# A change to a kernel

A Trainium2 kernel in raw Bass. Each change is traced through the code before it is run; then its result is given, and at the end why.

## The inputs

From the reference program:

~~~python
D_MODEL = 1024
BATCH = 1
SEQ = 256
DEPTH = 2
CHUNK = 64
D_MIX = D_MODEL
D_SSM = D_MIX // 2
SSM_GROUP_DIM = 16
SSM_GROUPS = D_SSM // SSM_GROUP_DIM
SSM_STATE = 64
D_ATTN = D_MIX - D_SSM
HEAD_DIM = 64
N_HEADS = D_ATTN // HEAD_DIM
N_KV_HEADS = 2
GQA_GROUP = N_HEADS // N_KV_HEADS
WINDOW = 128
WINDOW_CHUNKS = WINDOW // CHUNK
D_IN = D_SSM + D_ATTN + 2 * N_KV_HEADS * HEAD_DIM
D_FF = 2816
N_EXPERTS = 8
TOP_K = 2
D_FF_EXPERT = 3584
MOE_BLOCK = 128
N_DENSE = (DEPTH + 1) // 2
N_MOE = DEPTH // 2
RMS_EPS = 1e-6
NEG_INF = -1e30
kernel_name = "hybrid_s5_swa_sink_moe_adaln_trunk"
~~~

The reference program's inputs, by name, type and shape:

~~~text
x: float32 [1, 256, 1024]
c: float32 [1, 1024]
norm_mix_g: float32 [2, 1024]
norm_ffn_g: float32 [2, 1024]
w_ada: float32 [2, 1024, 6144]
b_ada: float32 [2, 6144]
w_in: float32 [2, 1024, 1280]
ssm_lam_re: float32 [2, 32, 64]
ssm_lam_im: float32 [2, 32, 64]
ssm_b_re: float32 [2, 32, 64, 16]
ssm_b_im: float32 [2, 32, 64, 16]
ssm_c_re: float32 [2, 32, 16, 64]
ssm_c_im: float32 [2, 32, 16, 64]
ssm_d: float32 [2, 512]
ssm_log_step: float32 [2, 32]
ssm_w_glu: float32 [2, 512, 512]
attn_sinks: float32 [2, 8]
out_norm_ssm_g: float32 [2, 512]
out_norm_attn_g: float32 [2, 512]
w_out: float32 [2, 1024, 1024]
ffn_w_gate: float32 [1, 1024, 2816]
ffn_w_up: float32 [1, 1024, 2816]
ffn_w_down: float32 [1, 2816, 1024]
moe_w_router: float32 [1, 1024, 8]
moe_w_gate: float32 [1, 8, 1024, 3584]
moe_w_up: float32 [1, 8, 1024, 3584]
moe_w_down: float32 [1, 8, 3584, 1024]
final_norm_g: float32 [1024]
~~~

## The kernel

This version passes the check below. Parts that the changes do not touch are left out, as marked.

~~~python
import math
from contextlib import ExitStack
import concourse.bass as bass
from concourse import mybir
F32 = mybir.dt.float32
F32R = mybir.dt.float32r
I32 = mybir.dt.int32
ALU = mybir.AluOpType
ACT = mybir.ActivationFunctionType
AX = mybir.AxisListType.X
P = 128
D = 1024
KC = D // P
T = 256
TT = T // P
DEPTH = 2
D_SSM, GROUP, STATE = 512, 16, 64
UT = D_SSM // P
PAIRS = (D_SSM // GROUP) * STATE // P
GT = P // GROUP
HD, HEADS, KVH = 64, 8, 2
HPK = HEADS // KVH
CH = 64
NCH = T // CH
D_FF = 2816
FT = D_FF // P
E, F_E = 8, 3584
FE_T = F_E // P
FG = F_E // 512
# ... lines 30 to 37 left out
SLOTS = 7
UNIT = 1024
SPLITS = 4
PER_JOB = 4 * FG + FE_T // 2
UPJ = 2 * PER_JOB
# ... lines 43 to 55 left out
SH_M, SC_M, G_M, SH_F, SC_F, G_F = range(6)
def build(nc, x, small, prm, bc, cst, w_ada, b_ada, w_in, w_glu, w_out, w_gate, w_up, w_down,
          moe_gate, moe_up, moe_down, final_g, out):
    with ExitStack() as ctx:
        sem = lambda name: ctx.enter_context(nc.semaphore(name))
        at = [(nc.sbuf_base + 63) // 64 * 64]
        def place(name, shape, dt=F32, offset=None):
            size = 4
            for n in shape[1:]:
                size *= n
            if offset is None:
                offset = at[0]
                at[0] += (size + 63) // 64 * 64
            return nc.alloc_sbuf_tensor_at(name, shape, dt, offset=offset)
# ... lines 70 to 73 left out
        ring = place("ring", [P, SLOTS, 2048])
        r_split = region(4 * 8192)
        r_tab = region(32768)
        r_blk = region(32768)
        xs = place("xs", [P, TT, D])
        xn = place("xn", [P, TT, D])
        r_hT = region(8192)
# ... lines 81 to 104 left out
        yT = place("yT", [P, 2 * UT, T], offset=r_split)
        uT = place("uT", [P, UT, T], offset=r_split + 8192)
        sig = place("sig", [P, UT, T], offset=r_split + 8192)
        qT = place("qT", [P, HPK, T], offset=r_split + 12288)
        kz = place("kz", [P, KVH, T], offset=r_split + 16384)
        vt = place("vt", [P, 3, P], offset=r_split + 18432)
        rot_a = place("rot_a", [P, 2, T], offset=r_split + 20480)
        rot_b = place("rot_b", [P, 2, T], offset=r_split + 22528)
        st_t = [place("st_t0", [P, 2, T], offset=r_split + 28672), place("st_t1", [P, 2, T])]
        bcs = place("bcs", [P, 4, 256], offset=r_split + 24576)
        resid = place("resid", [P, 2, 512], offset=r_split + 20480)
        tab_s = place("tab_s", [P, PAIRS, P], offset=r_split + 24576)
        tab_t = [place("tab_t0", [P, PAIRS, P], offset=r_split), xn[:].rearrange("p t (q n) -> p (t q) n", n=P)]
        cos_t = place("cos_t", [P, PAIRS, T], offset=r_tab)
        sin_t = place("sin_t", [P, PAIRS, T], offset=r_tab + 16384)
        b_re = place("b_re", [P, PAIRS, P], offset=r_blk)
        b_im = place("b_im", [P, PAIRS, P], offset=r_blk + 8192)
        c_re = place("c_re", [P, PAIRS, P], offset=r_blk + 16384)
        c_im = place("c_im", [P, PAIRS, P], offset=r_blk + 24576)
        z = xn[:, :, :].rearrange("p t (c n) -> p (t c) n", n=512)
        z_re = [z[:, 2 * b, :].rearrange("p (q n) -> p q n", q=2) for b in range(2)]
        z_im = [z[:, 2 * b + 1, :].rearrange("p (q n) -> p q n", q=2) for b in range(2)]
        sc = xn[:, :, :].rearrange("p t (h n) -> p t h n", h=HEADS)
# ... lines 128 to 133 stand in the diff
        w_lo = [place(f"w_lo{i}", [P, UNIT], F32R, offset=r_split + 8192 * i + 4096) for i in range(SPLITS)]
        e_act = place("e_act", [P, F_E], offset=r_tab)
        eT_hi = place("eT_hi", [P, FE_T, P], F32R, offset=r_tab + 14336)
        eT_lo = place("eT_lo", [P, FE_T, P], F32R, offset=r_tab + 28672)
        hg = place("hg", [P, KC, P], offset=r_tab + 43008)
        hg_hi = place("hg_hi", [P, KC, P], F32R, offset=r_tab + 47104)
        hg_lo = place("hg_lo", [P, KC, P], F32R, offset=r_tab + 51200)
# ... lines 141 to 164 left out
        ps = ctx.enter_context(nc.psum_tensor("ps", [P, 8, 512], F32))
# ... lines 166 to 177 left out
        mask_ch = const("mask_ch")
# ... lines 179 to 181 left out
        loaded = [sem(f"slot{i}_loaded") for i in range(SLOTS)]
        c_in, params_in, const_in, x_in, bc_in, gbias_in, fg_in, stored = (
            sem(n) for n in ("c_in", "params_in", "const_in", "x_in", "bc_in", "gbias_in", "fg_in", "stored"))
        c_silu, c_spread = sem("c_silu"), sem("c_spread")
        mod_psum, mod_taken, mod_summed, mod_mix, mod_ffn = (
            sem(n) for n in ("mod_psum", "mod_taken", "mod_summed", "mod_mix", "mod_ffn"))
        x_updated, squares, variance, deviation, normed = (
            sem(n) for n in ("x_updated", "squares", "variance", "deviation", "normed"))
        turned, hT_dve, hT_act = sem("turned"), sem("hT_dve"), sem("hT_act")
        projected, proj_out = sem("projected"), sem("proj_out")
        sv_step, sv_angle, sv_trig, sv_ready = (sem(n) for n in ("sv_step", "sv_angle", "sv_trig", "sv_ready"))
        table0, table0_sin, table0_cos, table1 = (sem(n) for n in ("table0", "table0_sin", "table0_cos", "table1"))
        matrices, bu_psum, bu_used, scanned, rotated = (
            sem(n) for n in ("matrices", "bu_psum", "bu_used", "scanned", "rotated"))
        y_psum, y_skip, y_gelu = sem("y_psum"), sem("y_skip"), sem("y_gelu")
        glu_psum, glu_sig, ssm_sq, attn_sq, ss_psum = (
            sem(n) for n in ("glu_psum", "glu_sig", "ssm_sq", "attn_sq", "ss_psum"))
        kz_zero = sem("kz_zero")
# ... lines 200 to 207 stand in the diff
        e_silu, e_prod, e_turned, eT_high, eT_ready = (
            sem(n) for n in ("e_silu", "e_prod", "e_turned", "eT_high", "eT_ready"))
        sel_made, sel_turned, selT_ready, gathered, hg_mod, hg_high, hg_ready = (
            sem(n) for n in ("sel_made", "sel_turned", "selT_ready", "gathered", "hg_mod", "hg_high", "hg_ready"))
        zeroed, y_out, scattered, last_scattered, added = (
            sem(n) for n in ("zeroed", "y_out", "scattered", "last_scattered", "added"))
        dve_step, dve_job, act_step, pool_step = (
            sem(n) for n in ("dve_step", "dve_job", "act_step", "pool_step"))
        def chain(eng, s):
            done = [0]
            def link(ins):
                done[0] += 1
                ins.then_inc(s, 1)
                eng.wait_ge(s, done[0])
            return link
        stream = []
        def cols(w, k0, kn, c0, cn):
            return w.rearrange("(k p) n -> p k n", p=P)[:, k0:k0 + kn, c0:c0 + cn]
# ... lines 226 to 229 left out
        def stream_mod(l, cg):
            for half in range(2):
                if (l, cg) in ON_DVE and (half == 0 or of_dve(l, cg) == KC):
                    used = (mod_summed, ON_DVE.index((l, cg)) + 1)
                else:
                    used = (mod_psum, MODS.index((l, cg)) + 1)
                stream.append((cols(w_ada[l], 4 * half, 4, 512 * cg, 512), (4, 512), used))
            at_mod[l, cg] = len(stream) - 2
        UNITS = [("u", 0), ("u", 1), ("u", 2), ("u", 3), ("q", 0), ("q", 1), ("q", 2), ("q", 3),
                 ("v", 0), ("k", 0), ("v", 1), ("v", 2)]
        def in_chunk(kind, which):
            c = {"u": 0, "q": 4, "k": 8, "v": 9}[kind] + (0 if kind == "v" else which)
# ... lines 242 to 249 stand in the diff
                for cg in range(4):
                    stream_mod(0, cg)
            for i in range(5):
                at_in[l, i] = len(stream)
                last = max(n for n, (kind, which) in enumerate(UNITS) if in_chunk(kind, which)[0] == i)
                stream.append((cols(w_in[l], 0, KC, 256 * i, 256), (KC, 256), (projected, 12 * l + last + 1)))
# ... lines 256 to 264 left out
            if l == 0:
                for g in range(GG):
                    at_gu[g] = len(stream)
                    for i, w in enumerate((w_gate, w_up)):
                        stream.append((cols(w[0], 0, KC, 256 * g, 256), (KC, 256), (e_low, 4 * g + 2 * i + 2)))
                    if g in GU_MODS:
# ... lines 271 to 287 stand in the diff
        block = ctx.enter_context(nc.Block())
        @block.sync
        def _(sp):
            sp.dma_start(smalls[:], small).then_inc(c_in, 16)
            def load(n):
                src, shape, _ = stream[n]
# ... lines 294 to 296 left out
                sp.dma_start(slot(n, shape), src).then_inc(loaded[n % SLOTS], 16)
# ... lines 298 to 301 left out
            def load_job(job, expert, first=False):
                def expert_cols(w, k0, kn, c0, cn):
                    return w[bass.ds(expert, 1)].rearrange("a (k p) n -> p (a k) n", p=P)[:, k0:k0 + kn, c0:c0 + cn]
                for k in range(PER_JOB):
                    if k < 4 * FG:
                        w = (moe_gate, moe_up)[k // 2 % 2][0]
                        src, shape = expert_cols(w, 4 * (k % 2), 4, 512 * (k // 4), 512), (4, 512)
                    else:
                        src, shape = expert_cols(moe_down[0], 2 * (k - 4 * FG), 2, 0, D), (2, D)
                    if first and k < SLOTS:
                        sp.wait_ge(*stream[base + k - SLOTS][2])
                    else:
                        sp.wait_ge(e_low, U0 + UPJ * job + 2 * (k - SLOTS + 1))
                    sp.dma_start(slot(base + k, shape), src).then_inc(loaded[(base + k) % SLOTS], 16)
# ... lines 316 to 350 left out
                    link(ins)
            return ins
        @block.gpsimd
        def _(pool):
            link = chain(pool, pool_step)
            def load_params(l):
                if l:
                    pool.wait_ge(gu_out, GG)
                pool.dma_start(bcs[:], bc[l]).then_inc(bc_in, 16)
            def load_gate(dst, src, s):
                pool.dma_start(dst[:], src.partition_broadcast(P)).then_inc(s, 16)
            def make_matrices(l):
                pool.wait_ge(bc_in, 16 * (l + 1))
# ... lines 364 to 370 stand in the diff
                    nc.gpsimd.tensor_tensor(o, v.unsqueeze(2).to_broadcast([P, UT, GT, STATE]),
                                            mask_ch.unsqueeze(1).unsqueeze(3).to_broadcast([P, UT, GT, STATE]),
                                            ALU.mult)
                cre, cim = (bcs[:, m, :].rearrange("p (q h) -> p q h", h=GROUP) for m in (2, 3))
                t0, t1 = (st_t[0][:, m, :].rearrange("p (q h) -> p q h", h=GROUP) for m in (0, 1))
                kr, ki, nkr, nki = (sv[n][:, l, :].unsqueeze(2).to_broadcast([P, PAIRS, GROUP])
                                    for n in ("cr", "ci", "t1", "t2"))
                nc.gpsimd.tensor_tensor(t0, cre, kr, ALU.mult)
                link(nc.gpsimd.tensor_tensor(t1, cim, ki, ALU.mult))
                nc.gpsimd.tensor_tensor(t0, t0, t1, ALU.subtract)
                nc.gpsimd.tensor_tensor(cre, cre, nki, ALU.mult)
                link(nc.gpsimd.tensor_tensor(cim, cim, nkr, ALU.mult))
                link(nc.gpsimd.tensor_tensor(cre, cre, cim, ALU.add))
                for v, dst in ((t0, c_re), (cre, c_im)):
                    for u in range(UT):
                        o = dst[:, 4 * u:4 * u + 4, :].rearrange("p q (g h) -> p q g h", h=GROUP)
                        ins = nc.gpsimd.tensor_tensor(
                            o, v[:, 4 * u:4 * u + 4, :].unsqueeze(2).to_broadcast([P, 4, GT, GROUP]),
                            mask_st.unsqueeze(3).to_broadcast([P, 4, GT, GROUP]), ALU.mult)
                ins.then_inc(matrices, 1)
            def turn_back(l, j):
                pool.wait_ge(scanned, 8 * l + j + 1)
                if 8 * l + j >= 2:
                    pool.wait_ge(y_psum, 8 * l + j - 1)
                if j == 0:
                    pool.wait_ge(matrices, l + 1)
# ... lines 397 to 407 left out
                nc.gpsimd.tensor_tensor(im, im, st_t[j % 2][:], ALU.add).then_inc(rotated, 1)
# ... lines 409 to 415 left out
            pool.wait_ge(matrices, 1)
# ... lines 417 to 422 left out
            load_gate(gate_m, b_ada[1, G_M * D:(G_M + 1) * D], gbias_in)
            pool.wait_ge(bu_used, 8)
            pool.wait_ge(out_psum, 5)
            pool.wait_ge(mod_psum, 9)
            pool.wait_ge(gbias_in, 48)
            load_gate(gate_f1, b_ada[1, G_F * D:(G_F + 1) * D], gbias_in)
            pool.wait_ge(turned, 8)
            first_columns(nc.gpsimd, 1, link, range(8), tab_t[1]).then_inc(table1, 1)
            load_params(1)
            nc.gpsimd.memset(kz[:], 0.0).then_inc(kz_zero, 1)
            make_matrices(1)
            for j in range(8):
                turn_back(1, j)
            pool.wait_ge(x_updated, 6)
            load_gate(gate_m, final_g, fg_in)
        @block.scalar
        def _(act):
            link = chain(act, act_step)
# ... lines 441 to 446 left out
                    A(xn[:, t, :], xs[:, t, :], ACT.Square, accum_out=sq_sum[:, t:t + 1]).then_inc(squares, 1)
                    act.wait_ge(variance, 2 * n + t + 1)
                    A(rstd[:, t:t + 1], rstd[:, t:t + 1], ACT.Sqrt).then_inc(deviation, 1)
            def modulate(n):
                which = n % 2
                act.wait_ge((mod_mix, mod_ffn)[which], n // 2 + 1)
                act.wait_ge(turned, 4 * (n + 1))
                for kc in range(4, KC):
                    A(hT[:, kc, :], ps[:, 2 + kc // 2, 256 * (kc % 2):256 * (kc % 2) + 256], ACT.Identity,
                      bias=mod_s[:, which, kc:kc + 1], scale=mod_a[:, which, kc:kc + 1]).then_inc(hT_act, 1)
            act.dma_start(prms[:], prm).then_inc(params_in, 16)
            act.dma_start(k_st[:], cst).then_inc(const_in, 16)
            act.wait_ge(c_in, 16)
# ... lines 460 to 468 left out
            for l in range(DEPTH):
# ... lines 470 to 475 left out
                for n, (kind, which) in enumerate(UNITS):
                    act.wait_ge(projected, 12 * l + n + 1)
                    if kind == "u":
                        nc.scalar.copy(uT[:, which, :], ps[:, 7, 0:T]).then_inc(proj_out, 1)
                    elif kind == "q":
                        nc.scalar.mul(qT[:, which, :], ps[:, 7, 0:T], HD ** -0.5).then_inc(proj_out, 1)
                    elif kind == "k":
                        act.wait_ge(kz_zero, l + 1)
                        link(nc.scalar.copy(kz[0:HD, 0, :], ps[0:HD, 7, 0:T]))
                        nc.scalar.copy(kz[HD:P, 1, :], ps[HD:P, 7, 0:T]).then_inc(proj_out, 1)
                    else:
                        nc.scalar.copy(vt[:, which, :], ps[:, 7, 0:P]).then_inc(proj_out, 1)
# ... lines 488 to 508 left out
                if l == 0:
                    def high(g, i):
                        src = chunk(act, at_gu[g] + i // 2)
                        act.wait_ge(e_free, 4 * g + i + 1)
                        nc.scalar.copy(w_hi[i][:], src[:, 4 * (i % 2):4 * (i % 2) + 4, :]).then_inc(e_high, 1)
# ... lines 514 to 516 left out
                if l == 0:
                    for half, done in ((0, hT_dve), (1, hT_act)):
                        act.wait_ge(done, 8)
                        nc.scalar.copy(hT_hi[:, 4 * half:4 * half + 4, :],
                                       hT[:, 4 * half:4 * half + 4, :]).then_inc(hT_high, 1)
                    def silu(g):
                        act.wait_ge(e_free, SPLITS + 4 * (g + 1))
                        if g:
                            act.wait_ge(gu_out, g)
                        A(sil[:], ps[:, 2 + 2 * (g % 2), :], ACT.Silu).then_inc(gu_silu, 1)
                    for g in range(GG):
                        for i in range(4):
                            if g or i >= 2:
                                high(g, i)
# ... lines 531 to 536 stand in the diff
            more = act.value_load(over[0:1, 0:1], min_val=0, max_val=1)
            def gathered_high(job):
                for h in range(2):
                    act.wait_ge(hg_mod, 2 * job + h + 1)
                    nc.scalar.copy(hg_hi[:, 4 * h:4 * h + 4, :], hg[:, 4 * h:4 * h + 4, :]).then_inc(hg_high, 1)
            def products_out(job):
                act.wait_ge(e_free, U0 + UPJ * job + SPLITS)
                act.wait_ge(scattered, 2 * job)
                for h in range(2):
                    nc.scalar.copy(y_sb[:, 512 * h:512 * h + 512], ps[:, 6 + h, :]).then_inc(y_out, 1)
            def act_job(job, first=False):
                for k in range(PER_JOB):
                    n = base + k
# ... lines 550 to 556 stand in the diff
                            gathered_high(0)
                            act.wait_ge(zeroed, 1)
                        products_out(job)
                    if k == 6:
                        act.wait_ge(sel_turned, job + 1)
                        nc.scalar.copy(selT[:].rearrange("p t n -> p (t n)"), ps[:, 4, 0:T]).then_inc(selT_ready, 1)
                    g = (k - 5) // 4
                    if (k - 5) % 4 == 0 and 0 <= g < FG:
                        act.wait_ge(e_free, U0 + UPJ * job + SPLITS + 2 * (4 * g + 4))
# ... lines 566 to 585 left out
        def _(dve):
# ... lines 587 to 589 left out
            def norm_tile(n, t):
                one = slice(t, t + 1)
                dve.wait_ge(squares, 2 * n + t + 1)
                TS(rstd[:, one], sq_sum[:, one], 1.0 / D, EPS, ALU.mult, ALU.add).then_inc(variance, 1)
# ... lines 594 to 603 left out
            def take(l, cg):
                m = MODS.index((l, cg))
                dve.wait_ge(mod_psum, m + 1)
                bank = ps[:, mod_bank(m), :]
                if cg // 2 in (G_M, G_F):
                    dve.wait_ge(gbias_in, 32 if l == 0 else 64)
                    dst = (gate_m if cg // 2 == G_M else (gate_f, gate_f1)[l])[:, 512 * (cg % 2):512 * (cg % 2) + 512]
                    ins = TTo(dst, dst, bank, ALU.add)
                else:
                    if m:
                        dve.wait_ge(mod_taken, m)
                    if (l, cg) in ON_DVE:
                        ins = V.tensor_copy(mod_raw[:, 4 * cg:4 * cg + 4], bank[:, 0:4])
                    for i in () if (l, cg) in ON_DVE else range(4):
                        ins = V.tensor_tensor_reduce(mod_diag[:, i, :], bank[:, P * i:P * i + P], ident, 1.0, 0.0,
                                                     ALU.mult, ALU.add, mod_raw[:, 4 * cg + i:4 * cg + i + 1])
                ins.then_inc(mod_taken, 1)
            def sum_mod(l, cg, ks):
                d = ON_DVE.index((l, cg))
                part = mod_acc[:, d % 3, :]
                for k in ks:
                    w = chunk(dve, at_mod[l, cg] + k // 4)[:, k % 4, :]
                    if k == 0:
                        if d >= 3:
                            dve.wait_ge(mod_psum, MODS.index(ON_DVE[d - 3]) + 1)
                        link(TS(part, w, c_act[:, 0:1], None, ALU.mult))
                    elif k < of_dve(l, cg) - 1:
                        link(STT(part, w, c_act[:, k:k + 1], part, ALU.mult, ALU.add))
                    else:
                        STT(part, w, c_act[:, k:k + 1], part, ALU.mult, ALU.add).then_inc(mod_summed, 1)
            def finish_mod(l, which):
                dve.wait_ge(mod_taken, 12 * l + (4 if which == 0 else 10))
                b = par(l, "b_ada").rearrange("p (m k) -> p m k", k=KC)
                raw = mod_raw[:].rearrange("p (m k) -> p m k", k=KC)
                shift, scale = (SH_M, SC_M) if which == 0 else (SH_F, SC_F)
                link(TTo(mod_s[:, which, :], raw[:, shift, :], b[:, shift, :], ALU.add))
                link(STT(mod_a[:, which, :], raw[:, scale, :], 1.0, b[:, scale, :], ALU.add, ALU.add))
                TTo(mod_a[:, which, :], mod_a[:, which, :], par(l, ("g_mix", "g_ffn")[which]),
                    ALU.mult).then_inc((mod_mix, mod_ffn)[which], 1)
                dve.wait_ge((mod_mix, mod_ffn)[which], l + 1)
            def modulate(n):
                which = n % 2
                dve.wait_ge(turned, 4 * n + 2)
                for kc in range(4):
                    TS(hT[:, kc, :], ps[:, 2 + kc // 2, 256 * (kc % 2):256 * (kc % 2) + 256],
                       mod_a[:, which, kc:kc + 1], mod_s[:, which, kc:kc + 1], ALU.mult, ALU.add).then_inc(hT_dve, 1)
            def state_scalars():
                a, b = PRM["lam_re"]
                lre = prms[:, :, a:b]
                a, b = PRM["lam_im"]
                lim = prms[:, :, a:b]
                t1, t2, t3 = sv["t1"][:], sv["t2"][:], sv["t3"][:]
# ... lines 656 to 688 left out
            V.tensor_copy(c_wide[:], c_act[:].unsqueeze(2).to_broadcast([P, KC, P])).then_inc(c_spread, 1)
# ... lines 690 to 694 left out
            for l in range(DEPTH):
# ... lines 696 to 710 left out
                def skip(u):
                    dve.wait_ge(y_psum, 8 * l + 2 * u + 2)
                    d0 = PRM["d_skip"][0] + u
                    STT(yT[:, u, :], uT[:, u, :], prms[:, l, d0:d0 + 1], ps[:, Y_BANK[u % 2], 0:T],
                        ALU.mult, ALU.add).then_inc(y_skip, 1)
                for j in range(8):
# ... lines 717 to 720 left out
                    dve.wait_ge(bu_psum, 8 * l + j + 1)
                    if 8 * l + j >= 2:
                        dve.wait_ge(rotated, 8 * l + j - 1)
# ... lines 724 to 727 left out
                    TTo(rot_b[:], re, sn, ALU.mult).then_inc(bu_used, 1)
                    dve.wait_ge(bu_used, 8 * l + j + 1)
# ... lines 730 to 737 left out
                    ins.then_inc(scanned, 1)
# ... lines 739 to 755 left out
                for t in range(TT):
                    dve.wait_ge(rotated, 8 * l + 7 + t)
# ... lines 758 to 774 left out
                TTo(sig[:], yT[:, 0:UT, :], yT[:, 0:UT, :], ALU.mult).then_inc(ssm_sq, 1)
# ... lines 776 to 785 left out
                for b in range(2):
                    src = ps[:, 6 + b, :].rearrange("p (c j n) -> p j c n", c=2, j=HPK)
                    dst = yT[:, UT:2 * UT, P * b:P * b + P].rearrange("p j (c n) -> p j c n", c=2)
# ... lines 789 to 791 left out
                TTo(sig[:], yT[:, UT:2 * UT, :], yT[:, UT:2 * UT, :], ALU.mult).then_inc(attn_sq, 1)
# ... lines 793 to 799 left out
                TS(head_ss[:, 2:4], ps[:, 5, 0:2], 1.0 / D_SSM, EPS, ALU.mult, ALU.add).then_inc(head_var, 1)
# ... lines 801 to 803 left out
                def join(t, n, bank, rs):
                    part = slice(512 * n, 512 * n + 512)
# ... lines 806 to 808 left out
                for n in range(2):
                    for t in range(TT):
                        dve.wait_ge(out_psum, 5 * l + (1, 1, 2, 3)[2 * n + t])
                        link(join(t, n, 2 * n + t, t))
                for t in range(TT):
                    dve.wait_ge(out_psum, 5 * l + 4 + t)
# ... lines 815 to 817 left out
                if l == 0:
                    def low(g, i):
                        dve.wait_ge(e_high, 4 * g + i + 1)
                        part = ring[:, (at_gu[g] + i // 2) % SLOTS, UNIT * (i % 2):UNIT * (i % 2) + UNIT]
                        TTo(w_lo[i][:], part, w_hi[i][:].bitcast(F32), ALU.subtract).then_inc(e_low, 1)
                    low(0, 0)
                modulate(2 * l + 1)
                if l == 0:
                    low(0, 1)
                    for half in range(2):
                        dve.wait_ge(hT_high, half + 1)
                        part = slice(4 * half, 4 * half + 4)
                        TTo(hT_lo[:, part, :], hT[:, part, :], hT_hi[:, part, :].bitcast(F32),
                            ALU.subtract).then_inc(hT_split, 1)
                    def product(g):
                        dve.wait_ge(gu_silu, g + 1)
                        TTo(a_T[:, 2 * g:2 * g + 2, :].rearrange("p f n -> p (f n)"), sil[:],
                            ps[:, 3 + 2 * (g % 2), :], ALU.mult).then_inc(gu_out, 1)
                    for g in range(GG):
                        for i in range(4):
                            if g or i >= 2:
                                low(g, i)
                            if g - 1 in GU_MODS:
                                sum_mod(*FFN_MODS[GU_MODS.index(g - 1)], (2 * i, 2 * i + 1))
                            if i == 2 and g - 2 in GU_MODS:
                                take(*FFN_MODS[GU_MODS.index(g - 2)])
# ... lines 844 to 858 stand in the diff
                            link(TTo(resid[:, n, :], ps[:, bank, :], gate_f[:, part], ALU.mult))
                            ins = TTo(xs[:, t, part], xs[:, t, part], resid[:, n, :], ALU.add)
                            if n == 0:
                                link(ins)
# ... lines 863 to 872 left out
            TTo(g2[:], top[:, :, 1], top[:, :, 0], ALU.subtract).then_inc(diff, 1)
# ... lines 874 to 880 left out
            TTo(chosen[:, :, 2 * E:], oh1[:, :, 0:1], oh2[:, :, 0:1], ALU.add).then_inc(picked, 1)
# ... lines 882 to 902 left out
            def gathered_mod(job):
                for kc in range(KC):
                    if kc % 4 == 0:
                        dve.wait_ge(gathered, 2 * job + kc // 4 + 1)
                    TS(hg[:, kc, :], ps[:, 2 * (kc // 4), P * (kc % 4):P * (kc % 4) + P],
                       mod_a[:, 1, kc:kc + 1], mod_s[:, 1, kc:kc + 1], ALU.mult, ALU.add).then_inc(
                           hg_mod if kc % 4 == 3 else dve_job, 1)
            def gathered_low(job):
                for h in range(2):
                    dve.wait_ge(hg_high, 2 * job + h + 1)
                    TTo(hg_lo[:, 4 * h:4 * h + 4, :], hg[:, 4 * h:4 * h + 4, :],
                        hg_hi[:, 4 * h:4 * h + 4, :].bitcast(F32), ALU.subtract).then_inc(hg_ready, 1)
            def add_products(job):
                dve.wait_ge(added, 4 * job)
                for t in range(TT):
                    dve.wait_ge(scattered, 2 * job + t + 1)
                    for h in range(2):
                        part = slice(512 * h, 512 * h + 512)
                        STT(acc[:, t, part], ps[:, (4, 5, 1, 3)[2 * t + h], :], gate_of[:, t, bass.ds(job, 1)],
                            acc[:, t, part], ALU.mult, ALU.add).then_inc(added, 1)
            choose(0)
            def dve_one(job, first=False):
                for k in range(PER_JOB):
# ... lines 926 to 933 stand in the diff
                        link(V.memset(selT[:], 0.0))
                        link(V.memset(ps[:, 6:8, :], 0.0))
                        V.memset(acc[:], 0.0).then_inc(zeroed, 1)
                        dve.wait_ge(zeroed, 1)
# ... lines 938 to 944 left out
                    if (k - 10) % 4 == 0 and 0 <= g < FG:
                        dve.wait_ge(eT_high, FG * job + g + 1)
                        hi = eT_hi[:, 4 * g:4 * g + 4, :].rearrange("p f n -> p (f n)").bitcast(F32)
                        TTo(eT_lo[:, 4 * g:4 * g + 4, :].rearrange("p f n -> p (f n)"), ps[:, 4 + g % 2, :], hi,
                            ALU.subtract).then_inc(eT_ready, 1)
# ... lines 950 to 968 left out
            for t in range(TT):
                dve.wait_ge(last_scattered, t + 1)
                for h in range(2):
                    part = slice(512 * h, 512 * h + 512)
# ... lines 973 to 978 left out
        def _(pe):
            M = nc.tensor.matmul
# ... lines 981 to 990 left out
            def mod_ones(l, cg):
# ... lines 992 to 994 left out
                part = mod_acc[:, d % 3, :]
# ... lines 996 to 1024 left out
            for l in range(DEPTH):
                turn(2 * l)
                def project(n):
                    kind, which = UNITS[n]
# ... lines 1029 to 1041 left out
                def drive(j):
                    pe.wait_ge(proj_out, 12 * l + UNITS.index(("u", j // 2)) + 1)
                    pe.wait_ge(matrices, l + 1)
                    if j >= 2:
                        pe.wait_ge(bu_used, 8 * l + j - 1)
# ... lines 1047 to 1050 left out
                    ins.then_inc(bu_psum, 1)
                def read_out(j):
                    pe.wait_ge(rotated, 8 * l + j + 1)
# ... lines 1054 to 1061 left out
                def score():
                    pe.wait_ge(proj_out, 12 * l + UNITS.index(("k", 0)) + 1)
                    pe.wait_ge(bu_used, 8 * (l + 1))
# ... lines 1065 to 1137 left out
                project_out(0, 1, 1).then_inc(out_psum, 1)
                project_out(1, 0, 2).then_inc(out_psum, 1)
                pe.wait_ge(attn_sq, 2 * l + 1)
                sum_squares(5)
                project_out(1, 1, 3).then_inc(out_psum, 1)
                pe.wait_ge(attn_sq, 2 * (l + 1))
                for t in range(TT):
# ... lines 1145 to 1147 left out
                    project_out(3, t, 5 + 2 * t).then_inc(out_psum, 1)
                if l == 0:
                    pe.wait_ge(out_psum, 5)
                    pe.sem_inc(e_free, 2)
                turn(2 * l + 1)
                if l == 0:
                    pe.sem_inc(e_free, SPLITS - 2)
                    for g in range(GG):
                        if g >= 2:
                            pe.wait_ge(gu_out, g - 1)
                        for i in range(4):
                            pe.wait_ge(e_low, 4 * g + i + 1)
                            if g == 0 and i < 2:
                                pe.wait_ge(hT_split, i + 1)
                            hi, lo = (v[i][:].rearrange("p (k n) -> p k n", k=4) for v in (w_hi, w_lo))
                            for kk in range(4):
                                kc = 4 * (i % 2) + kk
                                for f in range(2):
                                    o = ps[:, 2 + 2 * (g % 2) + i // 2, T * f:T * f + T]
                                    part = slice(P * f, P * f + P)
                                    M(o, hi[:, kk, part], hT_hi[:, kc, :], start=(kc == 0 and f == 0), stop=False,
                                      skip_group_check=True)
                                    M(o, hi[:, kk, part], hT_lo[:, kc, :], start=False, stop=False,
                                      skip_group_check=True)
                                    ins = M(o, lo[:, kk, part], hT_hi[:, kc, :], start=False, stop=(kc == KC - 1),
                                            skip_group_check=True)
                            ins.then_inc(e_free, 1)
                        if g - 1 in GU_MODS:
# ... lines 1176 to 1191 stand in the diff
                for i, kc in enumerate(AS_READY):
                    if t == 0:
                        wait_channels(3, kc)
                    ins = M(ps[:, 6, E * t:E * t + E], hT[:, kc, P * t:P * t + P], w_router[:, kc, :],
                            start=(i == 0), stop=(i == KC - 1))
# ... lines 1197 to 1202 left out
            M(ps[:, 7, 2 * E:3 * E], ones, chosen[:, 1, 0:E], start=False, stop=True).then_inc(rank_psum, 1)
# ... lines 1204 to 1221 left out
            def pe_one(job):
                for k in range(PER_JOB):
                    if k < 2:
                        pe.wait_ge(hg_ready, 2 * job + k + 1)
                    if k < 4 * FG:
                        g, which, half = k // 4, k // 2 % 2, k % 2
                        bank = ps[:, 2 * which + g % 2, :]
                        if half == 0 and which == 0 and g == 1:
                            pe.wait_ge(added, 4 * (job + 1))
                        if half == 0 and which == 0 and g >= 2:
# ... lines 1232 to 1238 stand in the diff
                                part = slice(512 * kc, 512 * kc + 512)
                                M(bank, hg_hi[:, kk, :], hi[:, part], start=(kk == 0), stop=False)
                                M(bank, hg_lo[:, kk, :], hi[:, part], start=False, stop=False)
                                ins = M(bank, hg_hi[:, kk, :], lo[:, part], start=False, stop=(kk == KC - 1))
                            ins.then_inc(e_free, 1)
# ... lines 1244 to 1250 stand in the diff
                                pe.wait_ge(eT_ready, FG * job + f // 4 + 1)
                            for h in range(2):
                                part = slice(512 * h, 512 * h + 512)
                                bank = ps[:, 6 + h, :]
                                M(bank, eT_hi[:, f, :], hi[:, part], start=(f == 0), stop=False)
                                M(bank, eT_lo[:, f, :], hi[:, part], start=False, stop=False)
                                ins = M(bank, eT_hi[:, f, :], lo[:, part], start=False, stop=(f == FE_T - 1))
                            ins.then_inc(e_free, 1)
# ... lines 1259 to 1288 left out
def kernel(x, c, norm_mix_g, norm_ffn_g, w_ada, b_ada, w_in, ssm_lam_re, ssm_lam_im,
# ... lines 1290 to 1296 left out
    cols = lambda v: np.asarray(v).reshape(-1, P).T
# ... lines 1298 to 1325 left out
    for name, a in (("x", x), ("small", small), ("prm", prm), ("bc", bc), ("cst", cst), ("w_ada", w_ada),
# ... lines 1327 to 1330 left out
        args.append(nc.dram_tensor(name + "_dram", arrays[name + "_dram"].shape, F32, kind="ExternalInput").ap())
    args.append(nc.dram_tensor("out_dram", (1, T, D), F32, kind="ExternalOutput").ap())
# ... lines 1333 to 1335 left out
~~~

## The check

Each version is built for the chip and then run in the instruction-level simulator with its race detector on. The run must end, and the outputs must be finite and agree with the reference within bounds. A version can fail by a data race, a semaphore race, a deadlock, NaN or inf, wrong values, a read of memory that it has not written, or a refusal by the build. The simulator fills memory that was never written with NaN and refuses most reads of bytes that still belong to an earlier tile. The race detector takes semaphore waits and drains, with what follows from them, as order. Queue order serves between TensorE's matmuls and transposes, except in the row-tile case below; on another engine it does not order a compute instruction's write after an earlier compute instruction's read, whatever the distance. It also counts as data races, when nothing orders them, two engines on one PSUM bank and 32-partition quadrant, reads included; two matmuls from different row tiles of one tiling mode into one bank and quadrant; and two Pool instructions in which different Q7 cores both read or both write the same 16 partitions, the cores being counted from each operand's start partition. A wait on an engine's compute instruction covers its earlier compute instructions. Most reads of SBUF or PSUM bytes last written under another tensor's name are refused, padding included.

## Change 1, to the kernel above

~~~diff
--- before.py
+++ after.py
@@ -128,6 +128,8 @@
         pT = place("pT", [P, TT, HEADS, P], offset=r_hT)
         a_T = place("a_T", [P, FT, T], offset=r_blk)
         hT_hi = place("hT_hi", [P, KC, T], F32R, offset=r_blk + FT * T * 4)
+        a_hi = place("a_hi", [P, 2, 2, T], F32R, offset=r_blk + FT * T * 4)
+        a_lo = place("a_lo", [P, 2, 2, T], F32R, offset=r_blk + FT * T * 4 + 4096)
         hT_lo = place("hT_lo", [P, KC, T], F32R, offset=r_hT)
         sil = place("sil", [P, 2 * T], offset=r_blk + FT * T * 4 + 8192)
         w_hi = [place(f"w_hi{i}", [P, UNIT], F32R, offset=r_split + 8192 * i) for i in range(SPLITS)]
@@ -200,8 +202,8 @@
         scores, shifted, exps, probs, probs_T, pT_act, pv_psum = (
             sem(n) for n in ("scores", "shifted", "exps", "probs", "probs_T", "pT_act", "pv_psum"))
         head_var, head_dev, head_ready = sem("head_var"), sem("head_dev"), sem("head_ready")
-        out_psum, hT_high, hT_split, gu_silu, gu_out, down_psum = (
-            sem(n) for n in ("out_psum", "hT_high", "hT_split", "gu_silu", "gu_out", "down_psum"))
+        out_psum, hT_high, hT_split, gu_silu, gu_out, a_high, a_split, down_psum = (
+            sem(n) for n in ("out_psum", "hT_high", "hT_split", "gu_silu", "gu_out", "a_high", "a_split", "down_psum"))
         logits, diff, diff_e, picked, rank_psum, routed = (
             sem(n) for n in ("logits", "diff", "diff_e", "picked", "rank_psum", "routed"))
         e_high, e_low, e_free = sem("e_high"), sem("e_low"), sem("e_free")
@@ -242,8 +244,8 @@
             return c // 2, P * (c % 2)
         FFN_MODS = MODS[10:]
         GG = FT // 2
-        GU_MODS = (0, 2, 3, 5, 6, 8)
-        DOWN_MODS = tuple(range(8))
+        GU_MODS = (0, 2, 3, 4, 6, 7, 8)
+        DOWN_MODS = (0, 1, 2, 3, 4, 6, 7)
         at_mod, at_in, at_glu, at_out, at_gu, at_down = {}, {}, {}, {}, {}, {}
         for l in range(DEPTH):
             if l == 0:
@@ -271,17 +273,17 @@
                         stream_mod(*FFN_MODS[GU_MODS.index(g)])
                 for n in range(GG):
                     at_down[n] = len(stream)
-                    stream.append((cols(w_down[0], 2 * n, 2, 0, D), (2, D), (down_psum, n + 1 + n // (GG - 1))))
+                    stream.append((cols(w_down[0], 2 * n, 2, 0, D), (2, D), (e_low, 4 * GG + 2 * n + 2)))
                     if n in DOWN_MODS:
                         stream_mod(*FFN_MODS[len(GU_MODS) + DOWN_MODS.index(n)])
-        U0 = 4 * GG
+        U0 = 6 * GG
         base = len(stream)
         def slot(n, shape):
             return ring[:, n % SLOTS, :].rearrange("p (a b) -> p a b", a=shape[0])
         def chunk(eng, n):
             eng.wait_ge(loaded[n % SLOTS], 16 * (n // SLOTS + 1))
             return slot(n, stream[n][1])
-        assert PER_JOB % SLOTS == 0 and UPJ % SPLITS == 0 and U0 % SPLITS == 0 and len(FFN_MODS) == len(GU_MODS) + len(DOWN_MODS)
+        assert PER_JOB % SLOTS == 0 and UPJ % SPLITS == 0 and 4 * GG % SPLITS == 0 and len(FFN_MODS) == len(GU_MODS) + len(DOWN_MODS)
         turns = PER_JOB // SLOTS
         def loaded_by(job, k):
             return 16 * ((base + k) // SLOTS + 1) + 16 * turns * job
@@ -364,7 +366,7 @@
                 pool.wait_ge(const_in, 16)
                 pool.wait_ge(sv_ready, 1)
                 if l:
-                    pool.wait_ge(down_psum, GG + 1)
+                    pool.wait_ge(e_free, U0 + SPLITS)
                 for m, dst in ((0, b_re), (1, b_im)):
                     o = dst[:].rearrange("p (u q) (b s) -> p u (q b) s", u=UT, b=2)
                     v = bcs[:, m, :].rearrange("p (u s) -> p u s", u=UT)
@@ -531,6 +533,16 @@
                         if g:
                             silu(g - 1)
                     silu(GG - 1)
+                    for n in range(GG):
+                        src = chunk(act, at_down[n])
+                        for i in range(2):
+                            u = 4 * GG + 2 * n + i
+                            act.wait_ge(e_free, u + 1)
+                            nc.scalar.copy(w_hi[u % SPLITS][:], src[:, i, :]).then_inc(e_high, 1)
+                        act.wait_ge(gu_out, GG if n == 0 else n + 1)
+                        if n >= 2:
+                            act.wait_ge(e_free, SPLITS + 4 * GG + 2 * n - 2)
+                        nc.scalar.copy(a_hi[:, n % 2], a_T[:, 2 * n:2 * n + 2, :]).then_inc(a_high, 1)
             act.wait_ge(diff, 1)
             A(g2[:], g2[:], ACT.Exp).then_inc(diff_e, 1)
             act.wait_ge(routed, 1)
@@ -550,7 +562,7 @@
                     act.wait_ge(loaded[n % SLOTS], loaded_by(job, k))
                     for u in (2 * k, 2 * k + 1):
                         act.wait_ge(e_free, U0 + UPJ * job + u + 1)
-                        nc.scalar.copy(w_hi[u % SPLITS][:],
+                        nc.scalar.copy(w_hi[(U0 + u) % SPLITS][:],
                                        ring[:, n % SLOTS, UNIT * (u % 2):UNIT * (u % 2) + UNIT]).then_inc(e_high, 1)
                     if k == 1:
                         if first:
@@ -844,15 +856,23 @@
                         if g:
                             product(g - 1)
                     product(GG - 1)
-                    for i in range(len(GU_MODS), len(FFN_MODS)):
-                        sum_mod(*FFN_MODS[i], range(KC))
-                        if i > len(GU_MODS):
-                            take(*FFN_MODS[i - 1])
-                    take(*FFN_MODS[-1])
+                    for n in range(GG):
+                        for i in range(2):
+                            u = 4 * GG + 2 * n + i
+                            dve.wait_ge(e_high, u + 1)
+                            TTo(w_lo[u % SPLITS][:], ring[:, at_down[n] % SLOTS, UNIT * i:UNIT * i + UNIT],
+                                w_hi[u % SPLITS][:].bitcast(F32), ALU.subtract).then_inc(e_low, 1)
+                        dve.wait_ge(a_high, n + 1)
+                        TTo(a_lo[:, n % 2], a_T[:, 2 * n:2 * n + 2, :], a_hi[:, n % 2].bitcast(F32),
+                            ALU.subtract).then_inc(a_split, 1)
+                        if n - 1 in DOWN_MODS:
+                            sum_mod(*FFN_MODS[len(GU_MODS) + DOWN_MODS.index(n - 1)], range(KC))
+                        if n - 3 in DOWN_MODS:
+                            take(*FFN_MODS[len(GU_MODS) + DOWN_MODS.index(n - 3)])
                     finish_mod(1, 0)
                     finish_mod(1, 1)
                     for t in range(TT):
-                        dve.wait_ge(down_psum, GG + t)
+                        dve.wait_ge(*((down_psum, 1), (e_free, U0 + SPLITS))[t])
                         for n in range(2):
                             bank = (6, 7, 0, 1)[2 * t + n]
                             part = slice(512 * n, 512 * n + 512)
@@ -926,8 +946,8 @@
                     n = base + k
                     for u in (2 * k, 2 * k + 1):
                         dve.wait_ge(e_high, U0 + UPJ * job + u + 1)
-                        TTo(w_lo[u % SPLITS][:], ring[:, n % SLOTS, UNIT * (u % 2):UNIT * (u % 2) + UNIT],
-                            w_hi[u % SPLITS][:].bitcast(F32), ALU.subtract).then_inc(e_low, 1)
+                        TTo(w_lo[(U0 + u) % SPLITS][:], ring[:, n % SLOTS, UNIT * (u % 2):UNIT * (u % 2) + UNIT],
+                            w_hi[(U0 + u) % SPLITS][:].bitcast(F32), ALU.subtract).then_inc(e_low, 1)
                     if k == 0 and first:
                         gathered_mod(0)
                         gathered_low(0)
@@ -1176,16 +1196,24 @@
                             mod_ones(*FFN_MODS[GU_MODS.index(g - 1)])
                     pe.wait_ge(gu_out, GG)
                     pe.wait_ge(mod_taken, 10 + len(GU_MODS))
-                    for n in range(FT // 2):
-                        w = chunk(pe, at_down[n])
-                        for t in range(TT):
-                            for h in range(2):
-                                for k in range(2):
-                                    f = 2 * n + k
-                                    ins = M(ps[:, (6, 7, 0, 1)[2 * t + h], :], a_T[:, f, P * t:P * t + P],
-                                            w[:, k, 512 * h:512 * h + 512], start=(f == 0), stop=(f == FT - 1))
-                            if t == TT - 1 or n == GG - 1:
-                                ins.then_inc(down_psum, 1)
+                    for n in range(GG):
+                        pe.wait_ge(a_split, n + 1)
+                        for k in range(2):
+                            f = 2 * n + k
+                            u = 4 * GG + f
+                            hi, lo = w_hi[u % SPLITS], w_lo[u % SPLITS]
+                            pe.wait_ge(e_low, u + 1)
+                            for t in range(TT):
+                                tokens = slice(P * t, P * t + P)
+                                for h in range(2):
+                                    bank, part = ps[:, (6, 7, 0, 1)[2 * t + h], :], slice(512 * h, 512 * h + 512)
+                                    M(bank, a_hi[:, n % 2, k, tokens], hi[:, part], start=(f == 0), stop=False)
+                                    M(bank, a_lo[:, n % 2, k, tokens], hi[:, part], start=False, stop=False)
+                                    ins = M(bank, a_hi[:, n % 2, k, tokens], lo[:, part],
+                                            start=False, stop=(f == FT - 1))
+                                if f == FT - 1 and t == 0:
+                                    ins.then_inc(down_psum, 1)
+                            ins.then_inc(e_free, 1)
                         if n - 2 in DOWN_MODS:
                             mod_ones(*FFN_MODS[len(GU_MODS) + DOWN_MODS.index(n - 2)])
             for t in range(TT):
@@ -1232,7 +1260,7 @@
                             pe.wait_ge(e_prod, FG * job + g - 1)
                         for i in range(2):
                             u = 2 * k + i
-                            hi, lo = w_hi[u % SPLITS], w_lo[u % SPLITS]
+                            hi, lo = w_hi[(U0 + u) % SPLITS], w_lo[(U0 + u) % SPLITS]
                             pe.wait_ge(e_low, U0 + UPJ * job + u + 1)
                             for kc in range(2):
                                 kk = 4 * half + 2 * i + kc
@@ -1244,7 +1272,7 @@
                     else:
                         for i in range(2):
                             u = 2 * k + i
-                            hi, lo = w_hi[u % SPLITS], w_lo[u % SPLITS]
+                            hi, lo = w_hi[(U0 + u) % SPLITS], w_lo[(U0 + u) % SPLITS]
                             pe.wait_ge(e_low, U0 + UPJ * job + u + 1)
                             f = 2 * (k - 4 * FG) + i
                             if f % 4 == 0:
~~~

### Trace

1. The hunks in order:
   - Places a_hi and a_lo (4096 bytes each) over hT_hi.
   - Adds semaphores a_high and a_split.
   - Makes GU_MODS 7 long and DOWN_MODS 7 long.
   - Frees a w_down ring slot by e_low, sets U0 = 66, and relaxes the assert.
   - make_matrices(1) waits e_free.
   - Act copies w_down units into w_hi and a_T into a_hi.
   - The MoE jobs index w_hi and w_lo by (U0 + u) % SPLITS (Act, DVE and PE hunks).
   - DVE makes w_lo and a_lo in the down phase, with the mod sums interleaved; its residual waits change.
   - PE's down product becomes three matmuls per half into banks 6, 7, 0, 1, with e_free added per unit.

2. Spaces. FT = 22, so a_T takes 22·256·4 = 22528 bytes at r_blk. hT_hi covers 22528 to 30720 and sil 30720 to 32768. a_hi [2,2,256] takes 22528 to 26624 and a_lo 26624 to 30720, so nothing is added outside the region. Is hT_hi still being read when a_hi is written? Act runs `act.wait_ge(gu_out, GG if n == 0 else n + 1)`, and its own silu(10) has already waited e_free for SPLITS + 44 = 48. Every gate/up matmul is then complete. The operands are SBUF F32R tensors under their own new names, filled by Act and DVE before PE waits a_split. This closes.

3. Counts. e_free gets 4 from the two sem_inc lines, then 44 from gate/up, then 22 from down, total 70 = U0 + SPLITS.
   - Down, n = 0: u = 44 waits e_free 45, which frees unit 40, the previous user of buffer 0. This matches.
   - Middle, n = 5: u = 54 waits 55, which frees unit 50; both use buffer 2.
   - Last, n = 10: u = 65 waits 66, which frees unit 61; both use buffer 1.
   - First MoE unit: 66 uses buffer 2 and waits 67, unit 62 freed, also buffer 2. The offset index in the three job hunks agrees with this.

4. The a_hi double buffer. For n = 2, Act waits e_free 4 + 44 + 2 = 50, meaning units 44 and 45 are done, the readers of a_hi[:, 0] at n = 0. For n = 10 it waits 66, units through 61, the readers at n = 8. DVE writes a_lo[:, n % 2] after a_high n + 1, so it inherits that wait. Closed.

5. Ring release. Entry `(e_low, 4 * GG + 2 * n + 2)` for n = 0 is 46, reached when DVE has subtracted unit 45, which followed Act's copies through e_high. PE no longer reads that slot, so the release is sufficient. At n = 10 it is 66 = U0, consistent with load_job's counts.

6. Mod sums. Gate/up sums come at g = 1, 3, 4, 5, 7, 8, 9 and takes at g = 2, 4, 5, 6, 8, 9, 10. Down sums come at n = 1, 2, 3, 4, 5, 7, 8; mod_ones at n = 2 to 6, 8, 9; takes at n = 3 to 7, 9, 10. All 14 finish. The take at n = 3 needs mod_ones after PE's n = 2, whose units DVE has already delivered, so no cycle appears. mod_bank's definition is left out, so the bank of the item that moved into gate/up cannot be checked.

7. Banks and reading out. At f = 21, t = 0, the matmul increments down_psum once, and DVE waits down_psum 1 for t = 0, banks 6 and 7. For t = 1 it waits e_free 70, the last unit. Banks 0 and 1 may still be written during t = 0's reading, but they are different banks. Start is set only at f = 0 of each bank, and each bank's region is 512 columns wide. Closed.

8. The new life of w_hi and w_lo brings in what shares r_split. w_hi[i] sits at r_split + 8192·i for 4096 bytes, and w_lo[i] 4096 above. In bytes, w_hi[2] is 16384 to 20480, w_hi[3] 24576 to 28672, w_lo[3] 28672 to 32768. kz is at 16384 for 2·256·4 = 2048 bytes, inside w_hi[2]. bcs is at 24576 for 4096 bytes, exactly w_hi[3]. When does layer 1 refill these? Pool runs first_columns after `pool.wait_ge(turned, 8)`, then load_params(1), which has `pool.wait_ge(gu_out, GG)` before `pool.dma_start(bcs[:], bc[l])`, then at once `nc.gpsimd.memset(kz[:], 0.0).then_inc(kz_zero, 1)`.

9. Does gu_out = 11 still mean the splits are free? With the old kernel it did, since the last of the 44 gate/up units precede product(10) and the down product read w straight from the ring. Now units 44 to 65 use the same buffers afterwards. Act at n = 0 copies units 44 and 45, waits gu_out 11, writes a_hi, then at n = 1 copies unit 46 into w_hi[2] and unit 47 into w_hi[3]. Pool passes the same gu_out 11 and writes kz and bcs.

10. Does another wait put Pool behind the down phase? The new `pool.wait_ge(e_free, U0 + SPLITS)` is inside make_matrices, and the call make_matrices(1) follows both the bcs DMA and the kz memset. Act, DVE and PE wait on neither kz_zero nor bc_in in the down code shown; Act's kz_zero wait belongs to the k projection. So the memset and Act's copy of unit 46 into 16384 to 18432 are two unordered writes, and PE's and DVE's reads of w_hi[2] are unordered with it too. The DMA has the same relation to unit 47 and to units 51, 55, 59 and 63. The Trainium skill's architecture page says engines run independently and synchronize only through semaphores, so nothing else supplies the order.

11. st_t[0] over w_lo[3] is written by Pool only after the e_free wait in make_matrices, so that overlap is ordered; r_blk's b_re and c_im are covered by the same wait.

12. Weighing. The arithmetic of buffers, counts and release holds. The overlap of kz and bcs with w_hi[2] and w_hi[3] is unordered on every schedule. A read refused for another tensor's name, or wrong weights, could follow from it, but the conflicting write is met before such a read. The forecast is a data race between Pool's memset or bcs DMA and the down phase's split buffers.

Verdict before the run: it fails with a data race (chance of passing: 4 in 100).

### Result

The version failed with a data race.

~~~text
RaceCondition: Single-core race (core 0)
WRITE(w_hi3_110) without proper synchronization with prior op WRITE(bcs_90) that updates bc_in to 32, but this WRITE only waited on bc_in >= 16. The prior op is SDMA packets on SWDGE queue 0 (qPoolDynamic) engines 0,1,2,3,4,5,6,7,8,9,10,11,12,13,14,15 (#5 on engine 0).
Prior Instruction I-1228 :  PL DMACopy wait:S[gu_out]>=11 out=[dt.float32@bcs_90_set:[[1024, 128], [1, 1024]]] in=[dt.float32@bc_dram_set+131072:[[1024, 128], [1, 1024]]] queue=qPoolDynamic mode=Copy oob_is_err=True cce_op=AluOpType.bypass single_packet=False ant_dge_precooked=False  update:S[bc_in]+=16
Current Instruction I-1610 : ACT TensorCopy wait:S[e_free]>=48 out=[dt.float32r@w_hi3_110_set:[[1024, 128], [1, 1024]]] in=[dt.float32@ring_49_set+13312:[[14336, 128], [1, 1024]]]  update:S[e_high]++1
~~~

## Trying a fix

Steps 8 to 10 found this fault. I-1228 is the Pool load of bcs at gu_out 11; I-1610 is Act's copy of unit 47 into w_hi[3], waiting e_free 48 with bc_in known only to 16. Waiting e_free 70 in load_params also covers the kz memset queued after it.

~~~diff
--- before.py
+++ after.py
@@ -358,5 +358,5 @@
             def load_params(l):
                 if l:
-                    pool.wait_ge(gu_out, GG)
+                    pool.wait_ge(e_free, U0 + SPLITS)
                 pool.dma_start(bcs[:], bc[l]).then_inc(bc_in, 16)
             def load_gate(dst, src, s):
~~~

At e_free 70 PE has finished unit 65, and through e_low and e_high all Act and DVE work on w_hi and w_lo is done; gu_out 11 is implied too. The bcs load and kz memset then follow every split user. No printed down-phase wait needs those Pool results, so no cycle appears. Gate/up had run when the race was reported, but the down phase's later mod sums and the MoE offsets remain unproven, mod_bank being left out. Chance of passing: 84 in 100.

The patched version passed the check.

The pass bears out the cause. It does not test the `kz` memset apart from the `bcs` load, and the patched version was not run on a chip. The patch cures the fault and keeps all of change 1. It gives up overlapping the load with the down product. Count 68, after unit 63, would free these bytes; the later wait for 70 in `make_matrices` is now redundant.

## Why change 1 failed

A buffer may be refilled only when something orders the refill after the last use of its bytes. Between Pool's load and the other engines' use of the split buffers, that has to be a semaphore wait or what follows from one. Before the change the down product read ring slots directly, so the old wait in `load_params` marked that last use.

A chip would likely be harmed too: `make_matrices(1)` reads `bcs` only after the whole down product. Unless the load landed after unit 63's last read, weights or parameters would be lost.

The trace in hindsight. The forecast was right, and steps 8 to 10 decided it. One count is off: step 3 speaks of three job hunks, but the diff has four, two of them on PE; its conclusion holds. Step 6 left `mod_bank` open because its lines are left out; the passing run shows no complaint there. The second overlap of step 10, the `kz` memset over `w_hi[2]` against unit 46, is real by the printed waits, though the message does not name it. The patched version orders it too, because the memset follows `load_params(1)` and its new wait on Pool.

To carry over. When a change lets buffers be used in a later phase, check every other tensor placed over their bytes, and whether the wait before its refill still marks the last use.
